# A change to a kernel

A Trainium2 kernel in raw Bass. Each change is traced through the code before it is run; then its result is given, and at the end why.

## The inputs

From the reference program:

~~~python
D_MODEL = 1024
BATCH = 1
SEQ = 256
DEPTH = 2
N_EVEN = (DEPTH + 1) // 2
N_ODD = DEPTH // 2
HEAD_DIM = 64
CONV_W = 3
A_W = D_MODEL // 2
B_W = D_MODEL - A_W
POOL_WINDOWS = (2, 4, 8, 16)
N_POOL = len(POOL_WINDOWS)
POOL_G = B_W // N_POOL
EV_IN_W = 3 * A_W + B_W
MIX_W = A_W + B_W
H_FOX = D_MODEL // (2 * HEAD_DIM)
H_MOBA = D_MODEL // (2 * HEAD_DIM)
H_ATT = H_FOX + H_MOBA
ATT_W = H_ATT * HEAD_DIM
OD_IN_W = 3 * ATT_W + H_FOX
ATTN_SCALE = HEAD_DIM ** -0.5
FOX_Q_BLOCK = 128
MOBA_BLOCK = 256
MOBA_TOPK = 3
MOBA_Q_CHUNK = 32
T5_BUCKETS = 32
T5_MAX_DIST = 128
FORGET_BIAS_INIT = 2.0
D_FF = 2816
RMS_EPS = 1e-6
GRID_W = 64
CTX_LEN = 256
N_MIXERS = 2
N_A = (DEPTH + 1) // 2
N_B = DEPTH // 2
MLA_HEADS = 8
QK_NOPE = 128
QK_ROPE = 64
V_DIM = 128
QK_DIM = QK_NOPE + QK_ROPE
Q_LORA = 384
KV_LORA = 256
ROPE_THETA = 10000.0
Q_BLOCK = 128
GM_CHUNK = 128
GM_GROUPS = 8
GM_HALF = 2 * D_MODEL
GM_GROUP_DIM = GM_HALF // GM_GROUPS
FFN_HIDDEN = 4 * D_MODEL
N_MOD = 6
def setup_inputs(seed=0):
    out = dict(first_inputs(seed))
    for name, value in second_inputs(seed + 1).items():
        if name != "x":
            out[name + "_2"] = value
    return out
def setup_inputs(seed=0):
    import zlib
    import numpy as np
    out = dict(_drawn_inputs(seed))
    spreads = {}
    factors = {'ffn_conv_b': 7.127,
     'ctx_2': 3.587,
     'norm_mix_g_2': 3.264,
     'mla_q_a_norm_2': 8.0,
     'mla_kv_a_norm_2': 8.0,
     'mla_q_norm_2': 8.0,
     'mla_k_norm_2': 8.0,
     'gm_ln_g_2': 5.544,
     'gm_ln_b_2': 24.295,
     'gm_bs_2': 5.722,
     'norm_ffn_g_2': 4.521}
    for name, (base, spread) in spreads.items():
        noise = np.random.default_rng([zlib.crc32(name.encode()), seed]).standard_normal(out[name].shape)
        drawn = base * np.exp(spread * noise) if base else spread * noise
        out[name] = jnp.asarray(drawn.astype(out[name].dtype))
    for name, factor in factors.items():
        out[name] = (out[name] * factor).astype(out[name].dtype)
    return out
~~~

## The kernel

This version passes the check below. Parts that the changes do not touch are left out, as marked.

~~~python
from contextlib import ExitStack
import concourse.bass as bass
from concourse import mybir
F32 = mybir.dt.float32
F32R = mybir.dt.float32r
ALU = mybir.AluOpType
ACT = mybir.ActivationFunctionType
AX = mybir.AxisListType
P = 128
S = 256
TT = S // P
D = 1024
KB = D // P
FF = 2816
FFB = FF // P
HID = 4096
# ... lines 17 to 57 left out
def build(nc, I, out):
    ctx = ExitStack()
    with ctx:
# ... lines 61 to 131 left out
        G_STEPS = FFB // 2
# ... lines 133 to 135 left out
        def add_gated(layer):
            u, g, t = gated_sources(layer)
            base = len(width)
            for j in range(G_STEPS + 1):
                if j < G_STEPS:
# ... lines 141 to 145 left out
            return base
        R_STEPS = HID // 256
        def relu_sources(layer):
            return f_src(I["ffn_w1_2"][layer]), t_src(I["ffn_w2_2"][layer], 2)
        def add_paired(f, t, steps):
            base = len(width)
# ... lines 152 to 156 left out
            return base
        T_FFN0 = add_gated(0)
        od_w = I["od_w_in"][0]
        T_QK = len(width)
# ... lines 161 to 168 left out
        T_FFN1 = add_gated(1)
        T_LA = len(width)
# ... lines 171 to 185 left out
        T_RELU0 = add_paired(*relu_sources(0), R_STEPS)
        T_GMV = len(width)
# ... lines 188 to 194 left out
        T_RELU1 = add_paired(*relu_sources(1), R_STEPS)
# ... lines 196 to 207 left out
        hi_done, lo_done, w_used = sem("hi_done"), sem("lo_done"), sem("w_used")
# ... lines 209 to 232 left out
        GM = group("gm", "v", "mu", "sq", "rstd", "norm", "gain", "ws_in", "ws_ps", "ws", "bs_in", "u", "vs", "m_ps",
                   "t", "prod", "ahi", "a_ready")
        block = ctx.enter_context(nc.Block())
        NORM = {n: k for k, n in enumerate(
            ["ev", "ffn0", "od", "ffn1", "ctx", "lat", "relu0", "gm", "relu1"])}
        H_READY = {"ffn0": 0, "od": 2, "ffn1": 4, "final": 6, "lat": 8, "relu0": 10, "gm": 12, "relu1": 14, "out": 16}
        RSTD = {n: k for k, n in enumerate(
            ["ev", "ffn0", "od", "ffn1", "ctx", "final", "lat", "relu0", "gm", "relu1"])}
        RCOL = dict({n: 2 * k for n, k in NORM.items()}, final=18)
        RESIDUAL = {n: k for k, n in enumerate(["ffn0", "od", "ffn1", "final", "relu0", "gm", "relu1", "out"])}
        MOD_COUNT = {"ctx": 1, "lat": 1, "relu0": 2, "gm": 3, "relu1": 4}
        @block.sync
        def _(sp):
# ... lines 246 to 254 left out
            def load_gated(layer, base):
                u, g, w = gated_sources(layer)
                first = base + 4 * LOOP0 - 2
                for t in range(base, first):
                    load(t)
                with sp.Fori(0, LOOP1 - LOOP0) as i:
                    j = Aff(LOOP0, i, 1)
                    views = [(u(j), KB, 256), (g(j), KB, 256), (w(j * 2 - 2), 1, D), (w(j * 2 - 1), 1, D)]
                    free = [sp.snap(val(j * 4 + (base - 2 + m - SLOTS + 1))) for m in range(4)]
# ... lines 264 to 268 left out
                for t in range(base + 4 * LOOP1 - 2, base + 4 * G_STEPS):
                    load(t)
            def load_paired(f, w, base, steps, loop0, loop1):
                first = base + 2 * loop0 - 1
                for t in range(base, first):
                    load(t)
                with sp.Fori(0, (loop1 - loop0) // 2) as i:
# ... lines 276 to 279 left out
                    free = [sp.snap(val(js[0] * 2 + (base - 1 + m - SLOTS + 1))) for m in range(4)]
# ... lines 281 to 285 left out
                for t in range(base + 2 * loop1 - 1, base + 2 * steps):
# ... lines 287 to 303 left out
            for t in range(T_EV + 1, T_FFN0):
                load(t)
            load_gated(0, T_FFN0)
            for t in range(T_QK, T_FFN1):
                load(t)
            load_gated(1, T_FFN1)
            for t in range(T_LA, T_RELU0):
                load(t)
            load_paired(*relu_sources(0), T_RELU0, R_STEPS, 2, 14)
            for t in range(T_GMV, T_GM):
                load(t)
            load_paired(f_src(gm_w), t_src(I["gm_w_out_2"][0], 2), T_GM, GM_STEPS, 2, 6)
            load_paired(*relu_sources(1), T_RELU1, R_STEPS, 2, 14)
# ... lines 317 to 328 left out
        def _(act):
            def split(t):
                t = t if isinstance(t, Aff) else Aff(t)
                if t.c >= N_TILES:
                    return
                s, w = t.c % SLOTS, width[t.c]
                act.wait_ge(raw_full[s], val(Aff(landed[t.c], t.reg, t.k * 16 // SLOTS)))
                if t.c >= SLOTS:
                    act.wait_ge(w_used, val(t - (SLOTS - 1)))
                nc.scalar.activation(w_hi[s][:, 0:w], raw[s][:, 0:w], ACT.Copy).then_inc(hi_done, 1)
# ... lines 339 to 366 left out
            def norm(name, src, gain, shift=None, late=None):
                squares(name, src)
                if late is not None:
                    split(late)
                gains(name, gain, shift)
# ... lines 372 to 418 left out
            def gated(n, base):
                g = FFN[n]
                def step(j, par):
                    u = j * 4 + (base - 2) if j.c else Aff(base)
# ... lines 423 to 443 left out
                for j in range(LOOP1, G_STEPS):
# ... lines 445 to 447 left out
                split(base + 4 * G_STEPS + 2)
            norm("ffn0", h, lambda b: col("ffn_norm_g", b), late=T_FFN0 + 3)
            gated(0, T_FFN0)
            norm("od", h, lambda b: col("mix_norm_g", 8 + b), late=T_QK + 3)
            for j in range(8):
                act.wait_ge(w_used, T_QK + j + 1)
                nc.scalar.activation(wk(512 * j, 512), ps[j % 4][:, :], ACT.Copy, scale=HD ** -0.5 if j < 4 else 1.0)\
                    .then_inc(AT["qk"], 1)
                split(T_QK + j + 4)
# ... lines 457 to 489 left out
            norm("ffn1", h, lambda b: col("ffn_norm_g", 8 + b), late=T_FFN1 + 3)
            gated(1, T_FFN1)
# ... lines 492 to 497 left out
            norm("lat", h, lambda b: mod[:, 24 + b:25 + b], lambda b: mod[:, 16 + b:17 + b], late=T_LA + 3)
# ... lines 499 to 508 left out
            act.wait_ge(w_used, T_LA + 2)
# ... lines 510 to 513 left out
            split(T_LA + 4)
            split(T_LA + 5)
            act.wait_ge(w_used, T_LA + 4)
# ... lines 517 to 533 left out
            split(T_LA + 6)
            split(T_LA + 7)
# ... lines 536 to 586 left out
            def relu(n, base):
                g = RELU[n]
                def step(j, par):
                    f = j * 2 + (base - 1) if j.c else Aff(base)
# ... lines 591 to 602 left out
                for j in range(14, R_STEPS):
                    step(Aff(j), j % 2)
            norm("relu0", h, lambda b: mod[:, 40 + b:41 + b], lambda b: mod[:, 32 + b:33 + b], late=T_RELU0 + 3)
            relu(0, T_RELU0)
            norm("gm", h, lambda b: mod[:, 24 + b:25 + b], lambda b: mod[:, 16 + b:17 + b], late=T_GMV + 3)
            gm_v = wk(0, 4096).rearrange("p (t d) -> p t d", t=TT)
            for c in range(4):
                act.wait_ge(w_used, T_GMV + 2 * c + 2)
# ... lines 611 to 613 left out
                if c < 3:
                    split(T_GMV + 2 * c + 4)
                    split(T_GMV + 2 * c + 5)
# ... lines 617 to 623 left out
            split(T_GMV + 10)
            split(T_GMV + 11)
# ... lines 626 to 644 left out
            norm("relu1", h, lambda b: mod[:, 40 + b:41 + b], lambda b: mod[:, 32 + b:33 + b], late=T_RELU1 + 3)
# ... lines 646 to 686 left out
        def _(dve):
# ... lines 688 to 692 left out
            def split(t):
                t = t if isinstance(t, Aff) else Aff(t)
                if t.c >= N_TILES:
                    return
                s, w = t.c % SLOTS, width[t.c]
                dve.wait_ge(hi_done, val(t + 1))
                nc.vector.tensor_tensor(w_lo[s][:, 0:w], raw[s][:, 0:w], w_hi[s][:, 0:w].bitcast(F32), ALU.subtract)\
                    .then_inc(lo_done, 1)
# ... lines 701 to 713 left out
            def norm(name, src, late=()):
                scale(name, src)
                take(name)
                for t in late:
                    split(t)
# ... lines 719 to 735 left out
                        hv = h[:, t, 512 * c:512 * c + 512]
                        add = nc.vector.tensor_tensor(hv, parts[c], hv, ALU.add)
                    add.then_inc(h_ready, 1)
            def ada(s, slot, kb, also=None):
                s = s if isinstance(s, Aff) else Aff(s)
                tile = side[:, s.c % SLOTS, :]
                dve.wait_ge(side_full[s.c % SLOTS], val(Aff(16 * (s.c // SLOTS + 1), s.reg, s.k * 4)))
                if also is not None:
                    nc.vector.scalar_tensor_tensor(acc[:, also, :], tile, cs[:, bass.ds(val(kb + 8), 1)], acc[:, also, :],
                                                   ALU.mult, ALU.add)
                nc.vector.scalar_tensor_tensor(acc[:, slot, :], tile, cs[:, bass.ds(val(kb), 1)], acc[:, slot, :],
                                               ALU.mult, ALU.add).then_inc(side_used, 1)
            def bias_cols(layer, comp):
                c = ROW["ada_b_2"] + 48 * layer + 8 * comp
                return vec[:, c:c + 8]
            def shift_cols(dst, sums, layer, comp):
                return nc.vector.tensor_tensor(mod[:, dst:dst + 8], sums, bias_cols(layer, comp), ALU.add)
            def gain_cols(dst, sums, layer, comp, g):
                chain(shift_cols(dst, sums, layer, comp))
                return nc.vector.scalar_tensor_tensor(mod[:, dst:dst + 8], mod[:, dst:dst + 8], 1.0, g, ALU.add, ALU.mult)
            def gate_rows(slot, banks, unit):
                dve.wait_ge(side_full[unit % SLOTS], 16 * (unit // SLOTS + 1))
                for c in range(2):
                    last = nc.vector.tensor_tensor(acc[:, slot, 512 * c:512 * c + 512], ps[banks[c]][:, :],
                                                   side[:, unit % SLOTS, 512 * c:512 * c + 512], ALU.add)
                last.then_inc(side_used, 1)
            dve.wait_ge(in_h, 16)
            scale("ev", h)
            split(T_EV)
            dve.wait_ge(vec_ps, 1)
            nc.vector.tensor_copy(vec[:, 0:N_ROWS], ps[4][:, 0:N_ROWS]).then_inc(vec_ready, 1)
            take("ev")
            nc.vector.memset(ev_cv[:, :, 0:2], 0.0)
            nc.vector.memset(ev_u[:, :, 0:16], 0.0).then_inc(EV["pin"], 1)
            split(T_EV + 1)
            split(T_EV + 2)
            split(T_EV + 3)
            dve.wait_ge(EV["pin"], 1)
            split(T_EV + 4)
            dve.wait_ge(EV["pool"], 2)
            split(T_EV + 5)
            chain(nc.vector.tensor_tensor(ev_s0[:, :, 1:272], ev_u[:, :, 1:272], ev_u[:, :, 0:271], ALU.add))
            chain(nc.vector.tensor_tensor(ev_s1[:, :, 3:272], ev_s0[:, 1:4, 3:272], ev_s0[:, 1:4, 1:270], ALU.add))
            chain(nc.vector.tensor_tensor(ev_s0[:, 2:4, 7:272], ev_s1[:, 1:3, 7:272], ev_s1[:, 1:3, 3:268], ALU.add))
            chain(nc.vector.tensor_tensor(ev_s1[:, 2, 15:272], ev_s0[:, 3, 15:272], ev_s0[:, 3, 7:264], ALU.add))
            sums = [ev_s0[:, 0, :], ev_s1[:, 0, :], ev_s0[:, 2, :], ev_s1[:, 2, :]]
            for g in range(4):
                nc.vector.tensor_tensor(ev_p[:, g, 0:16], sums[g][:, 16:32], pool_tab[:, g, :], ALU.mult)
                last = nc.vector.scalar_tensor_tensor(ev_p[:, g, 16:S], sums[g][:, 32:272], 1.0 / (2 << g),
                                                      ev_u[:, g, 32:272], ALU.mult, ALU.subtract)
            chain(last)
            nc.vector.tensor_tensor(ev_p[:, :, 0:16], ev_p[:, :, 0:16], ev_u[:, :, 16:32], ALU.subtract).then_inc(EV["pool_ready"], 1)
            for m in range(2):
                t = T_EV + 2 + 3 * m
                dve.wait_ge(EV["gate"], m + 1)
                dve.wait_ge(w_used, t + 2)
                nc.vector.tensor_tensor(ev_cv[:, :, 2:258], ps[(3 + 3 * m) % 4][:, :].rearrange("p (b t) -> p b t", b=2),
                                        ev_c, ALU.mult).then_inc(EV["prod"], 1)
                split(t + 4)
                dve.wait_ge(EV["tap2"], 2 * m + 2)
                for tap, done in ((1, EV["tap1"]), (0, EV["conv"])):
                    for b in range(2):
                        av = ev_a[:, b * S:b * S + S]
                        nc.vector.scalar_tensor_tensor(av, ev_cv[:, b, tap:tap + S], col("ev_conv_w", 4 * tap + 2 * m + b),
                                                       av, ALU.mult, ALU.add).then_inc(done, 1)
                    dve.wait_ge(done, 2 * m + 2)
                split(t + 5)
                if m == 0:
                    dve.wait_ge(EV["phi"], 1)
                    nc.vector.tensor_tensor(a_lo[:, 1024:2048], wk(1024, 1024), a_hi[:, 1024:2048].bitcast(F32), ALU.subtract)\
                        .then_inc(EV["pool_a"], 1)
                dve.wait_ge(w_used, t + 3)
                nc.vector.tensor_tensor(ev_y, ps[(4 + 3 * m) % 4][:, :], ev_a, ALU.mult).then_inc(EV["y"], 1)
                split(t + 6)
                dve.wait_ge(EV["yhi"], m + 1)
                c = slice(512 * m, 512 * m + 512)
                nc.vector.tensor_tensor(a_lo[:, c], ev_y, a_hi[:, c].bitcast(F32), ALU.subtract).then_inc(EV["a_ready"], 1)
            dve.wait_ge(EV["ybhi"], 1)
            nc.vector.tensor_tensor(a_lo[:, 1024:2048], wk(1024, 1024), a_hi[:, 1024:2048].bitcast(F32), ALU.subtract)\
                .then_inc(EV["a_ready"], 1)
# ... lines 816 to 822 stand in the diff
                g = FFN[n]
                def step(j, par, units):
                    u = j * 4 + (base - 2) if j.c else Aff(base)
                    dve.wait_ge(g["a0"], val(j * 2 + 2))
                    for shift, done in ((1, g["tap"]), (2, g["conv"])):
                        for b in range(2):
                            av = f_a0[:, b, shift:S]
                            tap = 2 - shift
                            nc.vector.scalar_tensor_tensor(av, ps[0][:, b * S:b * S + S - shift],
                                                           vcol("ffn_conv_w", j * 2 + (n * 3 * FFB + tap * FFB + b)),
                                                           av, ALU.mult, ALU.add).then_inc(done, 1)
                        if shift == 1:
                            dve.wait_ge(done, val(j * 2 + 2))
                    split(u + 4)
                    dve.wait_ge(g["silu"], val(j + 1))
                    dve.wait_ge(w_used, val(u + 2))
                    nc.vector.tensor_tensor(f_p, ps[1][:, :], f_s, ALU.mult).then_inc(g["prod"], 1)
                    split(u + 5)
                    dve.wait_ge(g["ahi"], val(j + 1))
                    c = slice(par * 512, par * 512 + 512)
                    nc.vector.tensor_tensor(a_lo[:, c], f_p, a_hi[:, c].bitcast(F32), ALU.subtract).then_inc(g["a_ready"], 1)
                    if units:
                        kb = j - LOOP0
                        if n == 0:
                            ada(kb * 2 + U_FFN0, 0, kb, 2)
                            ada(kb * 2 + (U_FFN0 + 1), 1, kb, 3)
                        else:
                            for c in range(4):
                                ada(kb * 4 + (U_FFN1 + c), c, kb)
                    if j.c:
                        split(u + 6)
                        split(u + 7)
                for j in range(LOOP0):
                    step(Aff(j), j % 2, False)
                if n == 1:
                    scale("ctx", hs)
                dve.wait_ge(acc_zero, n + 1)
                dve.wait_ge(cs_ready, 1)
                with dve.Fori(0, TRIPS) as i:
                    for m in range(2):
                        step(Aff(LOOP0 + m, i, 2), m, True)
                for j in range(LOOP1, G_STEPS):
                    step(Aff(j), j % 2, False)
                if n == 1:
# ... lines 867 to 873 stand in the diff
                c = 34 + 4 * (i % 2)
                one_over = 40 + 2 * (i % 2)
                nc.vector.reciprocal(st[:, one_over:one_over + 2], st[:, c:c + 2]).then_inc(AT["rec"], 1)
                dve.wait_ge(AT["rec"], i + 1)
                for t, (c0, c1) in enumerate(SEG):
                    nc.vector.tensor_scalar(at_s[:, i % 2, c0:c1], at_s[:, i % 2, c0:c1],
                                            st[:, one_over + t:one_over + t + 1], None, ALU.mult)\
                        .then_inc(AT["p"], 1)
            def at_out(i):
                dve.wait_ge(AT["ohi"], i + 1)
                r = HD * (i % 2)
                nc.vector.tensor_tensor(a_lo3[r:r + HD, i // 2, :], ps[4 + i % 2][r:r + HD, 0:S],
                                        a_hi3[r:r + HD, i // 2, :].bitcast(F32), ALU.subtract).then_inc(AT["a_ready"], 1)
            def at_decay(i):
                dve.wait_ge(AT["neg"], 1)
                dve.wait_ge(rows_out, 16)
                for t in range(TT):
                    nc.vector.tensor_scalar(at_l[:, i % 2, t, :], ones, zf[:, 3, 8 * t + i:8 * t + i + 1], None, ALU.mult)\
                        .then_inc(AT["lbc"], 1)
            def at_scores(i):
                dve.wait_ge(AT["s_ps"], i + 1)
                s, bank = at_s[:, i % 2, :], ps[i % 2]
                if i < FOX:
                    if i == 0:
                        dve.wait_ge(AT["f"], 1)
                    f = [zf[:, 4, 8 * t + i:8 * t + i + 1] for t in range(TT)]
                    nc.vector.scalar_tensor_tensor(s[:, 0:P], bank[:, 0:P], f[0], causal, ALU.add, ALU.add).then_inc(AT["s_sb"], 1)
                    nc.vector.tensor_scalar(s[:, P:2 * P], bank[:, P:2 * P], f[1], None, ALU.add).then_inc(AT["s_sb"], 1)
                    nc.vector.scalar_tensor_tensor(s[:, 2 * P:3 * P], bank[:, 2 * P:3 * P], f[1], causal, ALU.add, ALU.add)\
                        .then_inc(AT["s_sb"], 1)
                    dve.wait_ge(AT["s_sb"], 3 * i + 3)
                else:
                    s = bank
# ... lines 907 to 913 stand in the diff
            gain_cols(8, ps[4][:, 24:32], 0, 1, g_mix)
            shift_cols(16, ps[4][:, 0:8], 0, 0)
            gain_cols(24, ps[4][:, 8:16], 0, 1, g_mix).then_inc(mod_ready, 1)
            dve.wait_ge(in_small, 16 * 5)
            dve.wait_ge(AT["z_ps"], 1)
            for t in range(TT):
                nc.vector.tensor_tensor(zf[:, 0, 8 * t:8 * t + 8], ps[7][:, 8 * t:8 * t + 8], bf[:, :], ALU.add).then_inc(AT["z"], 1)
            dve.wait_ge(AT["z"], 2)
            chain(nc.vector.tensor_scalar(zf[:, 2, :], zf[:, 0, :], 0.0, None, ALU.min))
            nc.vector.scalar_tensor_tensor(zf[:, 1, :], zf[:, 2, :], 2.0, zf[:, 0, :], ALU.mult, ALU.subtract).then_inc(AT["nabs"], 1)
            split(T_QK + 4)
            dve.wait_ge(AT["ln"], 1)
            nc.vector.tensor_tensor(zf[:, 3, :], zf[:, 1, :], zf[:, 2, :], ALU.subtract).then_inc(AT["neg"], 1)
            for j in range(1, 4):
                split(T_QK + j + 4)
            dve.wait_ge(AT["f_ps"], 1)
            nc.vector.tensor_scalar(zf[:, 4, :], ps[6][:, 0:16], -1.0, None, ALU.mult).then_inc(AT["f"], 1)
            at_decay(0)
            at_decay(1)
            for j in range(4, 8):
                split(T_QK + j + 4)
            at_scores(0)
            at_scores(1)
            at_probs(0)
            for j in range(3):
                split(T_V + j + 4)
            dve.wait_ge(w_used, T_V + 4)
            for c in range(2):
                nc.vector.tensor_copy(at_v[:, 1, 512 * c:512 * c + 512], ps[6 + c][:, :]).then_inc(AT["v_sb"], 1)
            for i in range(HEADS):
                if i:
                    at_probs(i)
                if i == 0:
                    at_decay(2)
                if i and i + 1 < HEADS:
                    at_scores(i + 1)
                if i:
                    at_out(i - 1)
                if i + 3 < FOX:
# ... lines 953 to 962 stand in the diff
                dve.wait_ge(rstd_ready, 2 * RSTD["final"] + t + 1)
                final = nc.vector.scalar_tensor_tensor(h[:, t, :], h[:, t, :], rstd[:, 18 + t:19 + t],
                                                       side[:, U_BC1 % SLOTS, :], ALU.mult, ALU.mult)
                final.then_inc(h_ready, 1)
            dve.wait_ge(ada_ps, 2)
# ... lines 968 to 974 stand in the diff
            for t in range(KT):
                nc.vector.tensor_scalar(kva[:, t, 0:KVL], kva[:, t, 0:KVL], rstd[:, 20 + t:21 + t], None, ALU.mult)\
                    .then_inc(LA["kscaled"], 1)
            dve.wait_ge(LA["qrstd"], 1)
            for t in range(TT):
                nc.vector.tensor_scalar(cq[:, t, :], cq[:, t, :], rstd[:, 24 + t:25 + t], None, ALU.mult).then_inc(LA["qscaled"], 1)
            def turn(x):
                v = [y.rearrange("p t (a s c) -> p t a s c", a=2, s=2) for y in (x, la_rot, sin)]
                for s in range(2):
                    last = nc.vector.tensor_tensor(v[1][:, :, :, s, :], v[0][:, :, :, 1 - s, :], v[2][:, :, :, s, :], ALU.mult)
                chain(last)
                chain(nc.vector.tensor_tensor(x, x, cos, ALU.mult))
                return nc.vector.tensor_tensor(x, x, la_rot, ALU.add)
            for n, (c, lf) in enumerate(((slice(0, 1024), lf_kv), (slice(1024, 1792), lf_q))):
                dve.wait_ge(LA["lxf"], 5 if n else 2)
                nc.vector.tensor_copy(xn_hi[:, c], lf).then_inc(LA["lhi"], 1)
                dve.wait_ge(LA["lhi"], n + 1)
                nc.vector.tensor_tensor(xn_lo[:, c], lf, xn_hi[:, c].bitcast(F32), ALU.subtract).then_inc(LA["l_ready"], 1)
            dve.wait_ge(LA["kv_sb"], 4)
            chain(nc.vector.tensor_tensor(la_kpe, kva[:, :, KVL:], pe_g[:, 1:2, :].to_broadcast([P, KT, ROPE]), ALU.mult))
            chain(turn(la_kpe[:, TT:KT, :]))
            split(T_LA + 6)
            split(T_LA + 7)
            dve.wait_ge(ada_ps, 3)
            gate_rows(0, (6, 7), U_BC1 + 1)
            gate_rows(4, (4, 5), U_BC1 + 2)
            def la_keys(i):
                dve.wait_ge(LA["a_rstd"], 2 * i + 2)
                dve.wait_ge(LA["values"], i + 1)
                for m in range(2):
                    kv2 = ps[m][:, :].rearrange("p (t d) -> p t d", t=2)
                    r = rstd[:, 28 + 2 * m:30 + 2 * m].unsqueeze(2).to_broadcast([P, 2, NOPE])
                    nc.vector.tensor_tensor(la_kn[:, 2 * m:2 * m + 2, 0:NOPE], kv2[:, :, 0:NOPE], r, ALU.mult)
                nc.vector.tensor_tensor(la_kn[:, :, NOPE:], la_kpe, rstd[:, 28:32].unsqueeze(2).to_broadcast([P, KT, ROPE]),
                                        ALU.mult).then_inc(LA["kn"], 1)
            def la_queries(i):
                dve.wait_ge(LA["a_rstd"], 2 * i + 1)
                for t in range(TT):
                    last = nc.vector.tensor_scalar(la_qn[:, t, :], ps[2][:, QKD * t:QKD * t + QKD], rstd[:, 32 + t:33 + t],
                                                   None, ALU.mult)
                chain(last)
                qpe = la_qn[:, :, NOPE:]
                chain(nc.vector.tensor_tensor(qpe, qpe, pe_g[:, 0:1, :].to_broadcast([P, TT, ROPE]), ALU.mult))
                turn(qpe).then_inc(LA["qpe"], 1)
            la_queries(0)
            la_keys(0)
            split(T_HEAD + 4)
            for i in range(MH + 1):
                if i:
                    dve.wait_ge(LA["t_ps"], i)
                    nc.vector.tensor_copy(la_pt[:, 512:1024], ps[7][:, :]).then_inc(LA["pt_d"], 1)
                    if i < MH:
                        split(T_HEAD + i + 4)
                    else:
                        split(T_WO + 4)
                        split(T_WO + 5)
                if i + 1 < MH:
                    la_queries(i + 1)
                    la_keys(i + 1)
                if i < MH:
                    dve.wait_ge(LA["s_ps"], i + 1)
                    for t in range(TT):
                        last = nc.vector.tensor_reduce(st[:, 80 + t:81 + t], ps[4 + t][:, :], AX.X, ALU.max, negate=True)
                    chain(last)
                    nc.vector.tensor_scalar(st[:, 82:84], st[:, 80:82], QKD ** -0.5, None, ALU.mult).then_inc(LA["max"], 1)
                if i:
                    dve.wait_ge(LA["ohi"], i)
                    nc.vector.tensor_tensor(a_lo3[:, i - 1, :], ps[6][:, 0:S], a_hi3[:, i - 1, :].bitcast(F32), ALU.subtract)\
                        .then_inc(LA["a_ready"], 1)
                if i < MH:
                    dve.wait_ge(LA["exp"], 2 * i + 2)
                    nc.vector.reciprocal(st[:, 86:88], st[:, 84:86]).then_inc(LA["rec"], 1)
                    dve.wait_ge(LA["rec"], i + 1)
                    for t in range(TT):
                        nc.vector.tensor_scalar(la_p[:, t, :], la_p[:, t, :], st[:, 86 + t:87 + t], None, ALU.mult)\
                            .then_inc(LA["p"], 1)
            residual("relu0", T_RELU0 - 1, acc[:, 0, :], bank0=0)
            def relu(n, base):
                g = RELU[n]
                def step(j, par, units):
                    f = j * 2 + (base - 1) if j.c else Aff(base)
                    dve.wait_ge(g["relu"], val(j + 1))
                    nc.vector.tensor_tensor(r_s[par], r_r, r_r, ALU.mult).then_inc(g["sq"], 1)
                    split(f + 4)
                    dve.wait_ge(g["ahi"], val(j + 1))
                    c = slice(par * 512, par * 512 + 512)
                    nc.vector.tensor_tensor(a_lo[:, c], r_s[par], a_hi[:, c].bitcast(F32), ALU.subtract).then_inc(g["a_ready"], 1)
                    if units:
# ... lines 1063 to 1069 stand in the diff
                if n == 0:
                    dve.wait_ge(acc_zero, 3)
                else:
                    dve.wait_ge(ada_ps, 7)
                    gate_rows(1, (2, 3), U_BC3)
                with dve.Fori(0, 4) as i:
                    for m in range(2):
                        step(Aff(2 + m, i, 2), m, n == 0)
                with dve.Fori(0, 2) as i:
                    for m in range(2):
                        step(Aff(10 + m, i, 2), m, False)
                for j in range(14, R_STEPS):
                    step(Aff(j), j % 2, False)
            norm("relu0", h, late=[T_RELU0 + 2, T_RELU0 + 3])
            relu(0, T_RELU0)
            residual("gm", T_GMV - 1, acc[:, 4, :])
            dve.wait_ge(ada_ps, 4)
            g_mix1 = vec[:, ROW["norm_mix_g_2"] + 8:ROW["norm_mix_g_2"] + 16]
            g_ffn1 = vec[:, ROW["norm_ffn_g_2"] + 8:ROW["norm_ffn_g_2"] + 16]
# ... lines 1089 to 1095 stand in the diff
            split(T_GMV + 5)
            dve.wait_ge(GM["ws_ps"], 1)
            for c in range(2):
                nc.vector.tensor_copy(gm_wst[:, 512 * c:512 * c + 512], ps[2 + c][:, :]).then_inc(GM["ws"], 1)
            for j in range(2, 6):
                split(T_GMV + j + 4)
            dve.wait_ge(GM["v"], 8)
            chain(nc.vector.tensor_reduce(st[:, 56:58], st[:, 48:56].rearrange("p (t c) -> p t c", t=TT), AX.X, ALU.add))
            nc.vector.tensor_scalar(st[:, 58:60], st[:, 56:58], -1.0 / GMH, None, ALU.mult).then_inc(GM["mu"], 1)
            dve.wait_ge(GM["mu"], 1)
            dve.wait_ge(GM["sq"], 8)
            nc.vector.tensor_reduce(st[:, 60:62], st[:, 64:72].rearrange("p (t c) -> p t c", t=TT), AX.X, ALU.add)\
                .then_inc(GM["norm"], 1)
            dve.wait_ge(GM["rstd"], 1)
            def gm_norm(q):
                vv = [gm_v[:, t, 512 * q:512 * q + 512] for t in range(TT)]
                units = [U_BC2 + 1 + 2 * (q // 2) + m for m in range(2)]
                gain, shift = (side[:, u % SLOTS, 512 * (q % 2):512 * (q % 2) + 512] for u in units)
                for u in units:
                    dve.wait_ge(side_full[u % SLOTS], 16 * (u // SLOTS + 1))
                for t in range(TT):
                    last = nc.vector.scalar_tensor_tensor(vv[t], vv[t], st[:, 58 + t:59 + t], gain, ALU.add, ALU.mult)
                if q % 2:
                    last.then_inc(side_used, 1)
                    dve.wait_ge(side_used, units[0] + 1)
                else:
                    chain(last)
                for t in range(TT):
                    last = nc.vector.scalar_tensor_tensor(vv[t], vv[t], rstd[:, 36 + t:37 + t], shift, ALU.mult, ALU.add)
                if q % 2:
                    last.then_inc(side_used, 1)
                    dve.wait_ge(side_used, units[1] + 1)
                else:
                    chain(last)
            gm_norm(0)
            def gm_slice(j):
                return nc.vector.tensor_copy(gm_vs, gm_v[:, :, bass.ds(val(j * 256), 256)]).then_inc(GM["vs"], 1)
            def gm_step(j, par, blocks=(), more=True):
                f = j * 2 + (T_GM - 1) if j.c else Aff(T_GM)
                dve.wait_ge(GM["m_ps"], val(j + 1))
                nc.vector.tensor_tensor(gm_t[par].rearrange("p (b q) -> p b q", b=4), ps[2 + par][:, :].rearrange("p (b q) -> p b q", b=4),
                                        gm_bs[:, bass.ds(val(j * P), P)].unsqueeze(1).to_broadcast([P, 4, P]), ALU.add)\
                    .then_inc(GM["t"], 1)
                if more:
                    gm_slice(j + 1)
                if j.c == 0:
                    split(T_GMV + 10)
                else:
                    split(f + 4)
                dve.wait_ge(GM["t"], val(j + 1))
                dve.wait_ge(GM["u"], val(j + 1))
                nc.vector.tensor_tensor(gm_t[par], gm_t[par], gm_u, ALU.mult).then_inc(GM["prod"], 1)
                dve.wait_ge(GM["ahi"], val(j + 1))
                c = slice(par * 512, par * 512 + 512)
                nc.vector.tensor_tensor(a_lo[:, c], gm_t[par], a_hi[:, c].bitcast(F32), ALU.subtract).then_inc(GM["a_ready"], 1)
                for n, kb in enumerate(blocks):
                    if n:
                        dve.wait_ge(side_used, U_GM + 2 * kb.c)
                    for c in range(2):
                        ada(kb * 2 + (U_GM + c), c, kb)
                if j.c == 0:
                    split(T_GMV + 11)
                    split(f + 4)
                elif more:
                    split(f + 5)
            gm_slice(Aff(0))
            dve.wait_ge(GM["bs_in"], 16)
            gm_step(Aff(0), 0)
            gm_norm(1)
            gm_step(Aff(1), 1)
            gm_norm(2)
            gm_norm(3)
            dve.wait_ge(acc_zero, 4)
            with dve.Fori(0, 2) as i:
                for m in range(2):
                    gm_step(Aff(2 + m, i, 2), m, (Aff(m, i, 2),))
            for j in range(6, GM_STEPS):
                gm_step(Aff(j), j % 2, [Aff(2 * j - 8), Aff(2 * j - 7)], j + 1 < GM_STEPS)
            residual("relu1", T_RELU1 - 1, acc[:, 2, :])
            dve.wait_ge(ada_ps, 6)
            gain_cols(40, ps[3][:, 0:8], 1, 4, g_ffn1).then_inc(mod_ready, 1)
            norm("relu1", h, late=[T_RELU1 + 2, T_RELU1 + 3])
# ... lines 1178 to 1180 left out
        def _(pe):
# ... lines 1182 to 1221 left out
            def norm(name):
                k = NORM[name]
                for t in range(TT):
                    pe.wait_ge(hs_ready, 2 * k + t + 1)
                    for b in range(KB):
                        c = (b % 2) * S + t * P
                        last = nc.tensor.transpose(ps[b // 2][:, c:c + P], hs[:, t, b * P:b * P + P], ident)
                        if t == TT - 1 and b % 2 == 1:
                            last.then_inc(xt_ps, 1)
# ... lines 1231 to 1240 left out
            norm("ev")
# ... lines 1242 to 1272 left out
            def gated(n, base):
                g = FFN[n]
                def f_step(j):
                    u = j * 4 + (base - 2) if j.c else Aff(base)
# ... lines 1277 to 1282 left out
                def t_step(j, par, first=False, last=False):
                    pe.wait_ge(g["a_ready"], val(j + 1))
                    w = j * 4 + (base + 4) if j.c < G_STEPS - 1 else Aff(base + 4 * G_STEPS - 2)
# ... lines 1286 to 1295 left out
                for j in range(LOOP1, G_STEPS):
                    f_step(Aff(j))
                    t_step(Aff(j - 1), (j - 1) % 2)
                if n == 1:
                    pe.wait_ge(g["prod"], G_STEPS)
                    norm("ctx")
                t_step(Aff(G_STEPS - 1), (G_STEPS - 1) % 2, last=True)
            norm("ffn0")
            gated(0, T_FFN0)
            pe.wait_ge(side_used, U_FFN1)
            pe.wait_ge(h_ready, H_READY["od"] + 1)
            columns(0, 4, 0)
            columns(1, 4, 8)
            norm("od")
            columns(2, 4, 16)
            columns(3, 4, 24).then_inc(ada_ps, 1)
            for j in range(8):
                if j >= 4:
                    pe.wait_ge(AT["qk"], j - 3)
                f_tile(T_QK + j, j % 4, fresh="od" if j == 0 else None)
# ... lines 1316 to 1377 left out
            norm("ffn1")
            gated(1, T_FFN1)
# ... lines 1380 to 1382 left out
            t_tile(T_LA, range(4), True, False, free=False, bank0=0, **kv_tile)
            t_tile(T_LA + 1, range(4, 8), False, True, free=False, bank0=0, done=LA["a_ps"], **kv_tile)
# ... lines 1385 to 1388 left out
            norm("lat")
            t_tile(T_LA, range(4), True, False, bank0=6, fresh="lat", **kv_tile)
            t_tile(T_LA + 1, range(4, 8), False, True, bank0=6, fresh="lat", **kv_tile)
            t_tile(T_LA + 2, range(4), True, False, x=xn, bank0=4, n=QL)
            t_tile(T_LA + 3, range(4, 8), False, True, x=xn, bank0=4, n=QL)
# ... lines 1394 to 1408 left out
            def la_project(i, x, nk, tiles, base, n, where):
                for m in range(tiles):
                    for k in range(nk):
                        hi, lo = parts((T_HEAD + i) % SLOTS, base + k * n, n)
# ... lines 1413 to 1493 left out
            def relu(n, base):
                g = RELU[n]
                def f_step(j, par):
                    if j.c >= 2:
                        pe.wait_ge(g["relu"], val(j - 1))
                    f_tile(j * 2 + (base - 1) if j.c else Aff(base), par, fresh=f"relu{n}" if j.c == 0 else None)
                def t_step(j, par, first=False, last=False):
                    pe.wait_ge(g["a_ready"], val(j + 1))
                    w = j * 2 + (base + 2) if j.c < R_STEPS - 1 else Aff(base + 2 * R_STEPS - 1)
# ... lines 1503 to 1513 left out
                for j in range(14, R_STEPS):
                    f_step(Aff(j), j % 2)
                    t_step(Aff(j - 1), (j - 1) % 2)
                t_step(Aff(R_STEPS - 1), 1, last=True)
            norm("relu0")
# ... lines 1519 to 1523 left out
            norm("gm")
            rows(2, (4, 5)).then_inc(ada_ps, 1)
            for c in range(4):
# ... lines 1527 to 1530 left out
                for m in range(2):
                    t_tile(T_GMV + 2 * c + m, range(4 * m, 4 * m + 4), m == 0, m == 1, x=xn, bank0=GM_BANK[c], n=512,
                           fresh="gm" if c == 0 else None)
# ... lines 1534 to 1575 left out
            norm("relu1")
            relu(1, T_RELU1)
        @block.gpsimd
        def _(pool):
# ... lines 1580 to 1630 left out
            row_rstd("ffn0")
            side_loop(U_FFN0, 0, 0, 2, 3)
            row_rstd("od")
# ... lines 1634 to 1643 left out
            row_rstd("ffn1")
            pool.wait_ge(xt_ps, 4 * NORM["ffn1"] + 4)
# ... lines 1646 to 1652 left out
            row_rstd("lat")
# ... lines 1654 to 1675 left out
            pool.wait_ge(h_ready, H_READY["gm"] + 2)
            pool.dma_start(gm_ws.rearrange("p (g q) -> p g q", g=8), I["gm_ws_2"][0].rearrange("g p q -> p g q")).then_inc(GM["ws_in"], 16)
            row_rstd("gm")
# ... lines 1679 to 1682 left out
            pool.wait_ge(xn_ready, 4 * NORM["gm"] + 4)
            pool.dma_start(gm_bs, I["gm_bs_2"][0].rearrange("g p -> (g p)").partition_broadcast(P)).then_inc(GM["bs_in"], 16)
            pool.wait_ge(GM["norm"], 1)
# ... lines 1686 to 1749 left out
~~~

## The check

Each version is built for the chip and then run in the instruction-level simulator with its race detector on. The run must end, and the outputs must be finite and agree with the reference within bounds. A version can fail by a data race, a semaphore race, a deadlock, NaN or inf, wrong values, a read of memory that it has not written, or a refusal by the build. The simulator fills memory that was never written with NaN and refuses most reads of bytes that still belong to an earlier tile.

## Change 1, to the kernel above

~~~diff
--- before.py
+++ after.py
@@ -816,7 +816,7 @@
             split(T_POOL + 4)
             dve.wait_ge(rows_ps, 1)
             nc.vector.tensor_copy(bias_rows, ps[2][0:8, 0:511]).then_inc(rows_sb, 1)
-            for j in range(3):
+            for j in range(2):
                 split(T_EVO + j + 4)
             residual("ffn0", T_FFN0 - 1)
             def gated(n, base):
@@ -867,7 +867,7 @@
                     take("ctx")
                 residual("od" if n == 0 else "final", base + 4 * G_STEPS - 1)
                 split(base + 4 * G_STEPS + 2)
-            norm("ffn0", h, late=[T_FFN0 + 3])
+            norm("ffn0", h, late=[T_FFN0 + 2, T_FFN0 + 3])
             gated(0, T_FFN0)
             def at_probs(i):
                 dve.wait_ge(AT["exp"], 2 * i + 2)
@@ -907,7 +907,7 @@
                 for t, (c0, c1) in enumerate(SEG):
                     c = 32 + 4 * (i % 2) + t
                     nc.vector.tensor_reduce(st[:, c:c + 1], s[:, c0:c1], AX.X, ALU.max, negate=True).then_inc(AT["max"], 1)
-            norm("od", h, late=[T_QK + 3])
+            norm("od", h, late=[T_QK + 2, T_QK + 3])
             dve.wait_ge(ada_ps, 1)
             g_mix = vec[:, ROW["norm_mix_g_2"]:ROW["norm_mix_g_2"] + 8]
             shift_cols(0, ps[4][:, 16:24], 0, 0)
@@ -953,10 +953,10 @@
                     at_decay(i + 3)
             at_out(HEADS - 1)
             split(T_V + 7)
-            for j in range(3):
+            for j in range(2):
                 split(T_ODO + j + 4)
             residual("ffn1", T_FFN1 - 1)
-            norm("ffn1", h, late=[T_FFN1 + 3])
+            norm("ffn1", h, late=[T_FFN1 + 2, T_FFN1 + 3])
             gated(1, T_FFN1)
             dve.wait_ge(side_full[U_BC1 % SLOTS], 16 * (U_BC1 // SLOTS + 1))
             for t in range(TT):
@@ -968,7 +968,7 @@
             g_ffn = vec[:, ROW["norm_ffn_g_2"]:ROW["norm_ffn_g_2"] + 8]
             shift_cols(32, ps[3][:, 0:8], 0, 3).then_inc(side_used, 1)
             gain_cols(40, ps[3][:, 8:16], 0, 4, g_ffn).then_inc(mod_ready, 1)
-            norm("lat", h, late=[T_LA + 3])
+            norm("lat", h, late=[T_LA + 2, T_LA + 3])
             for j in range(4, 6):
                 split(T_LA + j)
             dve.wait_ge(LA["krstd"], 1)
@@ -1063,7 +1063,7 @@
                         kb = j - 2
                         for c in range(4):
                             ada(kb * 4 + (U_RELU0 + c), c, kb)
-                    if j.c:
+                    if 0 < j.c < R_STEPS - 1:
                         split(f + 5)
                 for j in range(2):
                     step(Aff(j), j % 2, False)
@@ -1089,7 +1089,7 @@
             shift_cols(16, ps[3][:, 0:8], 1, 0)
             shift_cols(32, ps[3][:, 16:24], 1, 3)
             gain_cols(24, ps[3][:, 8:16], 1, 1, g_mix1).then_inc(mod_ready, 1)
-            norm("gm", h, late=[T_GMV + 3])
+            norm("gm", h, late=[T_GMV + 2, T_GMV + 3])
             dve.wait_ge(ada_ps, 5)
             gate_rows(2, (4, 5), U_BC2)
             split(T_GMV + 4)
~~~

### Trace

1. The diff, all inside the VectorE program.
- Hunk 1: the loop before `residual("ffn0", ...)` drops `split(T_EVO + 6)`.
- Hunk 2: `norm("ffn0")` gains a late `split(T_FFN0 + 2)`.
- Hunk 3: `norm("od")` gains a late `split(T_QK + 2)`; no earlier split is removed for it.
- Hunk 4: the loop before `residual("ffn1", ...)` drops `split(T_ODO + 6)`; `norm("ffn1")` gains `split(T_FFN1 + 2)`.
- Hunk 5: `norm("lat")` gains `split(T_LA + 2)`; no earlier split is removed for it.
- Hunk 6: the relu `step` skips `split(f + 5)` when `j.c` is `R_STEPS - 1` = 15.
- Hunk 7: `norm("gm")` gains `split(T_GMV + 2)`.
- Touched throughout: `w_lo`, `raw`, `w_hi` slots `t % SLOTS`, semaphores `hi_done`, `lo_done`, `w_used`.

2. What the VectorE `split(t)` does: `dve.wait_ge(hi_done, val(t + 1))`, then `w_lo[s] = raw[s] - w_hi[s]`, with `.then_inc(lo_done, 1)`. `lo_done` is one cumulative count, so it names tile t only if every tile is split exactly once and in order. VectorE's split has no wait on `w_used`. The ScalarE split has one (`act.wait_ge(w_used, val(t - (SLOTS - 1)))`), and that reaches VectorE's split through `hi_done`.

3. Hunks 1 and 2. Is tile `T_FFN0 + 2` still split once? Before: `T_EVO + 4, +5, +6`, then late `T_FFN0 + 3`. In-order splitting in the passing code makes `T_EVO + 6 = T_FFN0 + 2`, so `T_FFN0 = T_EVO + 4`. After: `T_FFN0`, `T_FFN0 + 1`, residual, norm, `T_FFN0 + 2`, `T_FFN0 + 3`. The first gated step has `u = base` and continues with `split(u + 4)`. The sequence is intact; one split has moved later.

4. Can that delay block? TensorE needs tile `T_FFN0 + 2` only inside `gated(0)`, after its own `norm("ffn0")`. The residual waits for tile `T_FFN0 - 1`, already split. ScalarE's split of `T_FFN0 + 3` waits on `raw_full` and `w_used >= T_FFN0 + 4 - SLOTS`; with SLOTS = 4 (from `s.k * 4` standing for `k * 16 // SLOTS`) that is `T_FFN0`, met when tile `T_FFN0 - 1` is used. Its raw slot was freed by the split of `T_FFN0 - 1`. No cycle forms. Hunk 4 is the same arithmetic with `T_FFN1 = T_ODO + 4` and closes likewise.

5. Hunks 6 and 7. Relu step j > 0 has `f = 2j + base - 1`. Step 0 splits `base + 4`. Step 1 splits `base + 5`, `base + 6`. Step 8 splits `base + 19`, `base + 20`. Step 15 has `f = base + 29`: `base + 33`, and formerly `base + 34`. `add_paired` supplies `2 * R_STEPS` = 32 tiles (TensorE's last is `base + 2 * R_STEPS - 1`), so `T_GMV = T_RELU0 + 32` and `base + 34 = T_GMV + 2`. Hunk 6 removes it and hunk 7 restores it in `norm("gm")`. Inside the `Fori` loops `j.c` is 2, 3, 10, 11, all within `0 < j.c < 15`. For `relu(1)`, `base + 34` lies past the last tile if `T_RELU1`'s tiles end the list, and `if t.c >= N_TILES: return` already emitted nothing. This pair balances.

6. Hunk 3. The gated tail, for n = 0: step 10 has `u = base + 38` and splits `base + 42` to `base + 45`. There are `4 * G_STEPS` = 44 tiles (`residual(..., base + 4 * G_STEPS - 1)`), so `T_QK = T_FFN0 + 44`; step 10 covers up to `T_QK + 1`. After the residual stands the context line `split(base + 4 * G_STEPS + 2)`, which is `split(T_QK + 2)`. The diff leaves that line in place. The very next VectorE work is `norm("od", h, late=[T_QK + 2, T_QK + 3])`. Tile `T_QK + 2` is therefore split twice.

7. Counts. After the first `split(T_QK + 2)`, `lo_done = T_QK + 3`. After the duplicate it is `T_QK + 4`, the value that should mean tile `T_QK + 3` is done. From here `lo_done` runs one ahead. Hunk 5 repeats this: `gated(1)` ends with `split(T_LA + 2)`, `norm("lat")` splits it again, and the count runs two ahead.

8. Is the duplicate write ordered against TensorE's read of the same slot? `T_QK + 2` is read by `f_tile(T_QK + j, j % 4, ...)` at j = 2. The TensorE wait on `lo_done` is in lines left out; by step 2 the value for this tile is `T_QK + 3`, reached by the first split, before `scale("od")`. The duplicate writes `w_lo[(T_QK + 2) % 4]` after `take("od")`. TensorE's j = 0 tile waits for the fresh "od" activations, which come from ScalarE's `gains` and VectorE's `take`. An increment from `take` precedes the duplicate in program order and says nothing of it. No printed TensorE line between `norm("od")` and j = 2 waits on a VectorE increment issued after the duplicate: `columns(2..3)` has none printed, and `AT["qk"]` is ScalarE's, from j = 4. So a VectorE write and a TensorE read of `w_lo` are unordered. The bytes rewritten are equal, but the accesses still race.

9. Tile `T_QK + 3`. TensorE's j = 3 proceeds at `lo_done >= T_QK + 4`, which the duplicate supplies. The true `split(T_QK + 3)` writes its `w_lo` slot with no order against that read; a lost race gives the low part of tile `T_QK - 1`.

10. The raw slots. The duplicate reads `raw[(T_QK + 2) % 4]`. The loader's free wait is in lines left out; the printed `free` value `t - SLOTS + 1` equals `T_QK + 3` for tile `T_QK + 6`, which shares this slot. If that is taken on `lo_done`, the first split releases the DMA into the slot while VectorE still has the norm to run, and the duplicate's read is unordered with that DMA write. It could then read tile `T_QK + 6`'s bytes and leave a wrong `w_lo`. This would come earlier than step 8.

11. A semaphore fault? All `lo_done` increments come from VectorE, whose queue the Trainium skill's page "PSUM — Partial Sum Buffer" calls strict FIFO, so each threshold is met by one definite increment; it is merely the wrong one. A hang? Extra increments only release waits sooner, and the duplicate's `hi_done >= T_QK + 3` wait is already met. No new operand form or space is added, so the build has nothing new to refuse.

12. Weighing. Hunks 1, 2, 4, 6 and 7 balance. Hunks 3 and 5 duplicate a split because `split(base + 4 * G_STEPS + 2)` stayed. The missing order around the duplicate `split(T_QK + 2)` holds on every schedule: on `raw` against the next load, on `w_lo` against TensorE, then for later tiles through the shifted count. Wrong values are only possible and would show at the end. The forecast is a data race at the start of the "od" layer.

Verdict before the run: it fails with a data race (chance of passing: 3 in 100).

### Result

The version failed with a data race.

~~~text
RaceCondition: Single-core race (core 0)
READ(raw3) without proper synchronization with prior op WRITE(raw3) that updates raw_full3 to 256, but this READ only waited on raw_full3 >= 240. The prior op is SDMA packets on HWDGE queue of SP (qSPDynamicHW) engines 0,1,2,3,4,5,6,7,8,9,10,11,12,13,14,15 (#80 on engine 0).
Prior Instruction I-177 :  SP DMACopy wait:S[lo_done]>=60 out=[dt.float32@raw3_set:[[2048, 128], [256, 8], [1, 256]]] in=[dt.float32@in_od_w_in_set+1536:[[3080, 128], [394240, 8], [1, 256]]] queue=qSPDynamicHW mode=Copy oob_is_err=True cce_op=AluOpType.bypass single_packet=False ant_dge_precooked=True  update:S[raw_full3]+=16
Current Instruction I-2260 : DVE TensorTensor wait:S[hi_done]>=60 out=[dt.float32r@w_lo3_set:[[2048, 128], [1, 2048]]] in=[dt.float32@raw3_set:[[2048, 128], [1, 2048]], dt.float32@w_hi3_set:[[2048, 128], [1, 2048]]] op=AluOpType.subtract  update:S[lo_done]++1
~~~

## Trying a fix

Step 10 found it: `hi_done` >= 60 marks tile 59 = `T_QK + 2` in `raw3`, the READ's 240 is its own load, and I-177 loads tile 63 = `T_QK + 6` at `lo_done` >= 60. The stale tail split in VectorE's `gated` must go; that also mends `T_LA + 2`.

~~~diff
--- before.py
+++ after.py
@@ -867,5 +867,4 @@
                     take("ctx")
                 residual("od" if n == 0 else "final", base + 4 * G_STEPS - 1)
-                split(base + 4 * G_STEPS + 2)
             norm("ffn0", h, late=[T_FFN0 + 2, T_FFN0 + 3])
             gated(0, T_FFN0)
~~~

Each tile is again split once and in order: `T_QK + 1`, then `T_QK + 2` and `T_QK + 3` in `norm("od")`, and likewise from `T_LA`. The added risk is a wait cycle, since `T_LA + 2` now follows the "final" work and `take("lat")`. TensorE reads only `T_LA` and `T_LA + 1` before its own `norm("lat")`, so none is visible. Left-out lines that lean on the earlier split are the remaining doubt. Chance of passing: 93 in 100.

The patched version passed the check.

The pass confirms that deleting the tail split in `gated` removes the reported race, and it showed no fault behind it; the patched version was not run on a chip. The patch cures the fault and keeps every hunk. It gives up the earlier place of `T_QK + 2` and `T_LA + 2`, now split after `take`. The forecast's "TensorE reads only `T_LA` and `T_LA + 1`" rested partly on left-out lines. No hunk was tested alone.

## Why change 1 failed

The rule comes from the code: `lo_done` is one cumulative count, so it names a tile only if each tile is split once, in order. Before the change, `late` held only `T_QK + 3`, so the next load of the slot waited on the slot's one VectorE read.

A chip would be harmed (not run): the Trainium skill's "Trainium Architecture — The Big Picture" says engines synchronize only through semaphores, so a later tile's bytes can enter `w_lo`.

The trace in hindsight. Steps 6 and 10 decided the case and hold. One clause of step 8 is false: "The bytes rewritten are equal" is assured only while the raw slot still has the same tile, and the message shows the next tile's load unordered with the duplicate's read.

Step 10 guessed the semaphore ("If that is taken on `lo_done`"), as `load` is left out; the message confirms it, and it agrees with step 4's inferred SLOTS = 4. This race, not step 8's, is the one reported.

Steps 8 and 9 rested on left-out TensorE waits. Their `w_lo` races and step 7's second duplicate at `T_LA + 2` were not reported, and the patched version has neither duplicate. Steps 3 to 5 inferred tile offsets from left-out lines; the patched version keeps those edits and passes.

To carry over. When a change moves calls that increment a cumulative per-tile semaphore, list the tile indices in program order across helper boundaries and check that each appears exactly once. A duplicate rereads a slot that its first occurrence already released to the next DMA.
